# A change to a kernel

A Trainium2 kernel in Tile. Each change is traced through the code before it is run; then its result is given, and at the end why.

## The inputs

From the reference program:

~~~python
D_MODEL = 2048
BATCH = 1
SEQ = 256
DEPTH = 1
GRID_W = 64
D_MIX = D_MODEL
NH_A = 4
DH_A = D_MIX // 2 // NH_A
W_A = NH_A * DH_A
NH_B = 8
DH_B = (D_MIX - W_A) // NH_B
W_B = NH_B * DH_B
CHUNK = 64
WIN_ROWS_MAX = 8
WIN_COLS = 16
D_FF = ((8 * D_MODEL // 3 + 255) // 256) * 256
CONV_W = 3
N_MOD = 6
N_GATES = 4 * NH_A
IN_SIZES = (W_A, W_A, W_A, W_A, N_GATES, W_B, W_B, W_B)
IN_COLS = sum(IN_SIZES)
IN_SPLITS = tuple(int(s) for s in np.cumsum(IN_SIZES)[:-1])
EPS = 1e-6
DEPTH_2 = 2
N_MIXERS = 2
N_A = (DEPTH_2 + N_MIXERS - 1) // N_MIXERS
N_B = DEPTH_2 // N_MIXERS
NORM_EPS = 1e-6
SGU_BLOCK = 128
SGU_WIDTH = 2 * D_MODEL
SGU_GROUPS = 16
SGU_GROUP_DIM = SGU_WIDTH // SGU_GROUPS
MLA_HEADS = 16
Q_LORA_RANK = 448
KV_LORA_RANK = 512
QK_NOPE_DIM = 128
QK_ROPE_DIM = 64
V_HEAD_DIM = 128
MLA_WIDTH = MLA_HEADS * V_HEAD_DIM
ROPE_THETA = 10000.0
Q_BLOCK = 128
_drawn_inputs = setup_inputs
def setup_inputs(seed=0):
    out = dict(first_inputs(seed))
    for name, value in second_inputs(seed + 1).items():
        if name != "x":
            out[name + "_2"] = value
    return out
def setup_inputs(seed=0):
    import zlib
    import numpy as np
    out = dict(_drawn_inputs(seed))
    spreads = {}
    factors = {'g_norm1': 8.0,
     'g_head_a': 8.0,
     'rpb': 8.0,
     'g_norm2': 8.0,
     'conv_b': 8.0,
     'ada_b_2': 3.246,
     'post_g_2': 2.752,
     'sgu_norm_g_2': 6.012,
     'sgu_b_s_2': 5.077,
     'mla_q_norm_g_2': 8.0,
     'mla_kv_norm_g_2': 3.817}
    for name, (base, spread) in spreads.items():
        noise = np.random.default_rng([zlib.crc32(name.encode()), seed]).standard_normal(out[name].shape)
        drawn = base * np.exp(spread * noise) if base else spread * noise
        out[name] = __import__('jax').numpy.asarray(drawn.astype(out[name].dtype))
    for name, factor in factors.items():
        out[name] = (out[name] * factor).astype(out[name].dtype)
    return out
~~~

## The kernel

This version passes the check below. Parts that the changes do not touch are left out, as marked.

~~~python
import itertools
from contextlib import ExitStack
import numpy as np
import concourse.bass as bass
import concourse.tile as tile
from concourse import mybir
from concourse._compat import with_exitstack
F32 = mybir.dt.float32
F32R = mybir.dt.float32r
AF = mybir.ActivationFunctionType
ALU = mybir.AluOpType
AX = mybir.AxisListType
PSUM = bass.MemoryType.PSUM
P = 128
S = 256
NB = 2
D = 2048
KD = D // P
DFF = 5632
KF = DFF // P
NCOL = 1024
KSUB = 2
UNITS = ((0, 1), (1, 1)) + tuple((k, 2) for k in range(2, 16, 2))
CHUNKS = ((0, 1), (1, 1), (2, 2), (4, 2), (6, 4), (10, 6))
LOOK = 2
DIRECT = 10
PIN = True
FILL = 0.0
DELAY = 1
AHEAD = 3
QUICK = 0
HELD = 3
SPLITTERS = ("EngineType.DVE", "EngineType.Activation")
MORE = 1
ZB = 4
ZFROM = 2
ZSTEPS = 2
EXACT = lambda i, gi: i // 2 % 4 == 0
EPS = 1e-6
EXP_SET = "natural_log_exp_and_others"
C_ID, C_UP, C_LO, C_WIN, C_COS, C_SIN, C_REV, C_ALL = 0, 128, 256, 384, 448, 512, 576, 704
class Pinned:
    def __init__(self, tc, engine, state):
        self.tc, self.engine, self.state = tc, engine, state
    def __getattr__(self, name):
        f = getattr(self.engine, name)
        def call(*args, **kw):
            traced = self.tc.nc.cur_bb.bb.instructions
            n = len(traced)
            r = f(*args, **kw)
            if self.state["on"]:
                last = self.state["last"]
                for i in traced[n:]:
# ... lines 54 to 56 left out
                    if key in last:
                        self.tc.add_manual_dep(i, last[key], ORDER, reason="order")
# ... lines 59 to 62 left out
ORDER = mybir.DependencyInfo(mybir.DependencyClass.NoSync, mybir.DependencyReason.DATA)
def constants():
# ... lines 65 to 73 left out
    c[:, C_WIN:C_WIN + 64] = np.tile(np.where(inside, 0.0, 1e30), (2, 1))
# ... lines 75 to 81 left out
def net(ctx: ExitStack, tc: tile.TileContext, I, out: bass.AP, until=None):
    nc = tc.nc
    pin = {"on": False, "after": False, "engines": None, "last": {}}
    V, A, T, SY, G = (Pinned(tc, e, pin) for e in (nc.vector, nc.scalar, nc.tensor, nc.sync, nc.gpsimd))
    def pinned(on, after=False, engines=None):
        pin.update(on=on, after=after, engines=engines)
    def pool(name, bufs=1, stack=ctx, **kw):
        return stack.enter_context(tc.tile_pool(name=name, bufs=bufs, **kw))
# ... lines 90 to 93 left out
    def mm_bank():
        return ps.tile([P, 512], F32, tag="mm", name="mm", bufs=4)
    def at_bank():
        return ps.tile([P, 512], F32, tag="at", name="at", bufs=2)
    def ms_bank():
        return ps.tile([P, 512], F32, tag="ms", name="ms", bufs=2)
    def small(n, tag, bufs=4):
        return sm.tile([P, n], F32, tag=tag, name=tag, bufs=bufs)
    st_pool = [None]
    def stage8():
        return st_pool[0].tile([P, NB, NCOL], F32, tag="b8", name="b8", bufs=1)
    def stage4():
        return st_pool[0].tile([P, NB, 512], F32, tag="b4", name="b4", bufs=2)
    def quarter(j, shape, name, dt=F32):
        return keep.tile(shape, dt, tag=f"q{j}", name=name, bufs=1)
    def w512(tag="w512", bufs=4):
        return sm.tile([P, 512], F32, tag=tag, name=tag, bufs=bufs)
    s1 = ctx.enter_context(ExitStack())
    s1m = pool("s1m", stack=s1)
    f8 = st_pool[0] = pool("f8", stack=s1)
    def slot(tag, shape, name, dt=F32):
        return f8.tile(shape, dt, tag=tag, name=name, bufs=1)
    A.preload_act_table_set(EXP_SET)
    cst = keep.tile([P, C_ALL], F32, name="cst")
    vecT = keep.tile([P, 352 + 32], F32, name="vecT")
    x = keep.tile([P, NB, D], F32, name="x")
    ones = keep.tile([P, P], F32, name="ones")
    mhalf = keep.tile([P, 8], F32, name="mhalf")
    adaT = keep.tile([P, 12, KD], F32, name="adaT")
    biasT = keep.tile([P, 12, KD], F32, name="biasT")
    cond = keep.tile([P, 2 * KD], F32, name="cond")
    mods = keep.tile([P, 5, KD], F32, name="mods")
    ident = cst[:, C_ID:C_ID + P]
    flip = cst[:, C_REV:C_REV + P]
    ones_r = keep.tile([P, P], F32R, name="ones_r")
    V.memset(ones, 1.0)
    V.tensor_copy(ones_r, ones)
    V.memset(mhalf, -0.5)
    rows = slot("f0", [P, 16, P], "rows")
    brows = rows[0:96, 4:6]
    G.memset(rows[:, 0:4], 0.0)
    SY.dma_start(out=rows[0:16, 3, :], in_=I["c"].rearrange("o (k p) -> (o k) p", p=P))
    SY.dma_start(out=rows[16:32, 3, :], in_=I["c_2"].rearrange("o (k p) -> (o k) p", p=P))
    SY.dma_start(out=cst, in_=I["cst"])
    def fm(name, row0, blk, n, width=P, src=None):
        src = I[name] if src is None else src
        SY.dma_start(out=rows[row0:row0 + n, blk, 0:width], in_=src)
    flat = lambda n, p=P: I[n].rearrange("o (k p) -> (o k) p", p=p)
    def load_first():
        SY.dma_start(out=brows[:, 0, :], in_=flat("b_ada"))
        fm("g_norm1", 0, 0, 16, src=flat("g_norm1"))
        fm("g_norm2", 16, 0, 16, src=flat("g_norm2"))
        fm("pre_g_2", 32, 0, 32, src=flat("pre_g_2"))
        fm("g_head_a", 64, 0, 8, src=flat("g_head_a"))
    def load_second():
        SY.dma_start(out=brows[:, 1, :], in_=flat("ada_b_2"))
        cw = I["conv_w"][0].rearrange("j (k p) -> (j k) p", p=P)
        fm("cw", 0, 1, 128, src=cw[0:128])
        fm("cw", 0, 2, 4, src=cw[128:132])
        fm("cb", 4, 2, 44, src=flat("conv_b"))
    def load_third():
        fm("pg", 48, 2, 32, src=flat("post_g_2"))
        fm("ng", 80, 2, 16, src=I["sgu_b_s_2"][0])
        fm("kv", 96, 2, 4, src=flat("mla_kv_norm_g_2"))
        fm("qn", 100, 2, 4, width=112, src=flat("mla_q_norm_g_2", 112))
    def transpose_first():
        pt = ms_bank()
        T.transpose(pt[:, 0:96], brows[:, 0, :], ident[0:96, 0:96])
        T.transpose(pt[:, 96:168], rows[0:72, 0, :], ident[0:72, 0:72])
        V.tensor_copy(biasT[:, 0:6, :].rearrange("p s k -> p (s k)"), pt[:, 0:96])
        V.tensor_copy(vecT[:, 0:72], pt[:, 96:168])
    def transpose_rest():
        pt = ms_bank()
        T.transpose(pt[:, 0:96], brows[:, 1, :], ident[0:96, 0:96])
        T.transpose(pt[:, 96:224], rows[:, 1, :], ident)
        T.transpose(pt[:, 224:328], rows[0:104, 2, :], ident[0:104, 0:104])
        V.tensor_copy(biasT[:, 6:12, :].rearrange("p s k -> p (s k)"), pt[:, 0:96])
        V.tensor_copy(vecT[:, 112:344], pt[:, 96:328])
    def vec(r0, n, blk=0):
        base = (0, 112, 240)[blk] + r0
        return vecT[:, base:base + n]
    pc = ms_bank()
    T.transpose(pc[:, 0:32], rows[0:32, 3, :], ident[0:32, 0:32])
    cT = small(32, "s32")
    V.tensor_copy(cT, pc[:, 0:32])
    e32 = small(32, "s32")
    A.activation(e32, cT, AF.Exp, scale=-1.0)
    V.tensor_scalar(out=e32, in0=e32, scalar1=1.0, scalar2=None, op0=ALU.add)
    V.reciprocal(e32, e32)
    V.tensor_mul(cond, cT, e32)
    def raw_tile():
        return wp.tile([P, KSUB * NCOL], F32, tag="raw", name="raw", bufs=4)
    ada_sets = [("w_ada", 0, j, 0) for j in range(6)] + [("ada_w_2", l, j, 16) for l in range(2) for j in range(3)]
    def ada_products(sets, c0, width, new_raw):
        wn, l, j, k0 = ada_sets[sets[0]]
        ns = len(sets)
        acc = wp.tile([P, NCOL], F32, tag="acc", name="acc", bufs=2)[:, 0:ns * width]
        kpp = KSUB * NCOL // (ns * width)
        src = I[wn][l, :, j * D:(j + ns) * D].rearrange("(k p) (s n) -> p k s n", p=P, s=ns)[:, :, :, c0:c0 + width]
        for kp in range(KD // kpp):
            raw = new_raw()
            for s in range(ns):
                SY.dma_start(out=raw.rearrange("p (k s n) -> p k s n", k=kpp, s=ns)[:, :, s],
                             in_=src[:, kp * kpp:(kp + 1) * kpp, s])
            for k in range(kpp):
                kb = kp * kpp + k
                cs = cond[:, k0 + kb:k0 + kb + 1]
                rk = raw[:, k * ns * width:(k + 1) * ns * width]
                if kb == 0:
                    V.tensor_scalar(out=acc, in0=rk, scalar1=cs, scalar2=None, op0=ALU.mult)
                else:
                    V.scalar_tensor_tensor(out=acc, in0=rk, scalar=cs, in1=acc, op0=ALU.mult, op1=ALU.add)
                if kb < KD - 1:
                    yield "load" if k == kpp - 1 else "product"
        return acc
    def ada_fold(acc):
        pf = ms_bank()
        nb = acc.shape[1] // P
        for b in range(nb):
            T.matmul(pf[:, b:b + 1], lhsT=acc[:, b * P:(b + 1) * P], rhs=ones[:, 0:1], start=True, stop=True)
        return pf[:, 0:nb]
    def ada_store(pf, sets, c0):
        ns, s0 = len(sets), sets[0]
        nb = pf.shape[1] // ns
        cs = slice(c0 // P, c0 // P + nb)
        V.tensor_tensor(out=adaT[:, s0:s0 + ns, cs], in0=pf.rearrange("p (s n) -> p s n", s=ns),
                        in1=biasT[:, s0:s0 + ns, cs], op=ALU.add)
    def ada_unit(si, c0):
        steps = ada_products([si], c0, NCOL, raw_tile)
        while True:
            try:
                if next(steps) == "load":
                    yield
            except StopIteration as done:
                ada_store(ada_fold(done.value), [si], c0)
                yield
                return
    def ada_gen():
        for si in range(2, len(ada_sets)):
            for half in range(2):
                yield from ada_unit(si, half * NCOL)
    ada = ada_gen()
    ada_state = {"done": 0, "credit": 0.0}
    def ada_step():
        try:
            next(ada)
            ada_state["done"] += 1
        except StopIteration:
            pass
    def ada_until(nsets):
        while ada_state["done"] < (nsets - 2) * 16:
            ada_step()
    def stage(total, rate, first=5.0, last=7.0):
        ada_state.update(rate=rate, at=0.0, first=first, last=total - last, credit=0.0)
    def tick(amount):
        ada_state["at"] += amount
        if ada_state["first"] <= ada_state["at"] <= ada_state["last"]:
            ada_state["credit"] += amount * ada_state["rate"]
            while ada_state["credit"] >= 1.0:
                ada_state["credit"] -= 1.0
                ada_step()
    def per_load(nn):
        return 4 if nn <= 512 else 2
    def load_piece(W, ks, i, m, n0, nn):
        r0, pr = ks[i]
        raw = raw_tile()[0:pr, 0:m * nn]
        SY.dma_start(out=raw.rearrange("p (k n) -> p k n", k=m),
                     in_=W[r0:r0 + m * pr, n0:n0 + nn].rearrange("(k p) n -> p k n", p=pr))
        return raw
    more = {"pool": None, "bufs": 0}
    turns = itertools.count()
    def split(src):
        pr, n = src.shape
        turn = next(turns) % (3 + more["bufs"])
        pl, tg, bufs = (wp, "", 3) if turn < 3 else (more["pool"], "x", more["bufs"])
        hi = pl.tile([P, NCOL], F32R, tag="hi" + tg, name="hi", bufs=bufs)[0:pr, 0:n]
        lo = pl.tile([P, NCOL], F32R, tag="lo" + tg, name="lo", bufs=bufs)[0:pr, 0:n]
        A.copy(hi, src)
        V.tensor_tensor(out=lo, in0=src, in1=hi.bitcast(F32), op=ALU.subtract)
        return hi, lo
    def products(hi, lo, kb0, acts, nn, nb, banks, first, last, toks=range(NB)):
        pr = hi.shape[0]
        for b in toks:
            bs = slice(b * P, (b + 1) * P)
            for k, (xh, xl) in enumerate(acts):
                for w, a, st, sp in ((hi, xh, kb0 + k == first, False), (lo, xh, False, False),
                                     (hi, xl, False, kb0 + k == last)):
                    for c in range(nn // nb):
                        T.matmul(banks[b][c][:, 0:nb], lhsT=a[0:pr, bs], rhs=w[:, k * nn + c * nb:k * nn + (c + 1) * nb],
                                 start=st, stop=sp)
    def products_direct(w, kb0, acts, nn, nb, banks, first, last):
        pr = w.shape[0]
        for b in range(NB):
            for k, a in enumerate(acts):
                for c in range(nn // nb):
                    T.matmul(banks[b][c][:, 0:nb], lhsT=a[0:pr, b * P:(b + 1) * P],
                             rhs=w[:, k * nn + c * nb:k * nn + (c + 1) * nb], start=kb0 + k == first, stop=kb0 + k == last)
    def new_banks(nn, nb):
        return [[mm_bank() for _ in range(nn // nb)] for _ in range(NB)]
    def side_banks():
        return [[at_bank()] for _ in range(NB)]
    def stream_steps(W, ks, groups, lhs, evac, exact=None, opens=False, closes=None):
        last = len(ks) - 1
        for gi, (n0, nn, nb) in enumerate(groups):
# ... lines 298 to 335 left out
            yield
    def stream(*args, **kw):
        for _ in stream_steps(*args, **kw):
            pass
    def kblocks(rows_, p=P):
        return [(i * p, p) for i in range(rows_ // p)]
    def cgroups(c0, n, width=512, nb=512):
        return [(c0 + i * width, width, nb) for i in range(n // width)]
    def split_lhs(spool, srcT, order=None, pair=None):
        have = {}
        def get(i, gi):
            if i % 2 == 0:
                kb = order[i] if order else i
                if pair is None:
                    h = spool.tile([P, 2, S], F32R, tag="sh", name="sh", bufs=3)
                    l = spool.tile([P, 2, S], F32R, tag="sl", name="sl", bufs=3)
# ... lines 352 to 360 left out
    def row_bc(cols, dst):
        n = cols.shape[1]
        ch = sm.tile([P, 2, n], F32R, tag="ch", name="ch", bufs=2)
        V.tensor_copy(ch[:, 0], cols)
        V.tensor_tensor(out=ch[:, 1], in0=cols, in1=ch[:, 0].bitcast(F32), op=ALU.subtract)
        for c in range(0, n, 4):
            pt = ms_bank()
            for part in range(2):
                dg = sm.tile([P, 512], F32R, tag="w512", name="dg", bufs=4)
# ... lines 370 to 374 left out
    def row_load(src, n0, n, dst):
        SY.dma_start(out=dst, in_=bass.AP(tensor=src.tensor, offset=n0, ap=[[0, P], [1, n]]))
    def rsqrt_mean(dst, sums, n, width):
        V.tensor_scalar(out=dst, in0=sums, scalar1=1.0 / n, scalar2=EPS, op0=ALU.mult, op1=ALU.add)
        G.tensor_tensor(out=dst, in0=dst, in1=mhalf[:, 0:width], op=ALU.pow)
    def ssq_acc(src, acc):
        j = w512("junk", 1)
        A.activation(j[:, 0:src.shape[-1]], src, AF.Square, accum_out=acc)
    def fold(parts):
        s = small(1, "s1", 8)
        V.tensor_reduce(out=s, in_=parts, axis=AX.X, op=ALU.add)
        return s
    def rsqrt_of(parts, t):
        r = small(1, "rt", 8)
        rsqrt_mean(r, fold(parts[:, t * 4:t * 4 + 4]), D, 1)
        return r
    H = [[None, None], [None, None]]
    def new_half(f):
        for part in range(2):
            H[part][f] = quarter(2 * part + f, [P, 8, S], "h", F32R)
    def h_part(part, kb, n=1):
        return H[part][kb // 8][:, kb % 8:kb % 8 + n, :]
    def h_scaled(k0, rs):
        xs = sm.tile([P, NB, 512], F32, tag="xs", name="xs", bufs=2)
        for t, r in rs.items():
            V.tensor_scalar(out=xs[:, t, :], in0=x[:, t, k0 * P:(k0 + 4) * P], scalar1=r, scalar2=None, op0=ALU.mult)
        return xs
    def h_store(kb, n, ts, pt, a, b):
        w = len(ts) * P
        ht = w512()
        for k in range(n):
            A.activation(ht[:, k * w:(k + 1) * w], pt[:, k * w:(k + 1) * w], AF.Identity,
                         scale=a[:, kb + k:kb + k + 1], bias=b[:, kb + k:kb + k + 1])
        h3 = ht.rearrange("p (k s) -> p k s", k=n)
        c = slice(ts[0] * P, (ts[-1] + 1) * P)
        hh, hl = h_part(0, kb, n)[:, :, c], h_part(1, kb, n)[:, :, c]
        V.tensor_copy(hh, h3)
        V.tensor_tensor(out=hl, in0=h3, in1=hh.bitcast(F32), op=ALU.subtract)
    def h_first(t, r, a, b):
        if t == 0:
            new_half(0)
        for k0 in range(0, KD // 2, 4):
            xs = h_scaled(k0, {t: r})
            pt = ms_bank()
            for k in range(4):
                T.transpose(pt[:, k * P:(k + 1) * P], xs[:, t, k * P:(k + 1) * P], ident)
            pinned(t == 0 and k0 == 0, engines=SPLITTERS)
            h_store(k0, 4, (t,), pt, a, b)
            pinned(False)
    def h_second(rs, a, b):
        new_half(1)
        for k0 in range(KD // 2, KD, 4):
            xs = h_scaled(k0, dict(enumerate(rs)))
            for k in range(0, 4, 2):
                h_store(k0 + k, 2, range(NB), transpose_pair(xs, k * P), a, b)
    def scale_plus_one(dst, sc, g):
        V.scalar_tensor_tensor(out=dst, in0=sc, scalar=1.0, in1=g, op0=ALU.add, op1=ALU.mult)
    def evac_tm(banks, dst, nb=512, scale=None):
        for t in range(NB):
            for c, bk in enumerate(banks[t]):
                d = dst[:, t, c * nb:(c + 1) * nb]
                if scale is not None:
                    A.mul(d, bk[:, 0:nb], scale)
                elif c % 2:
                    V.tensor_copy(d, bk[:, 0:nb])
                else:
                    A.copy(d, bk[:, 0:nb])
    def transpose_pair(src, col, width=P, perm=None):
        pt = ms_bank()
        for k in range(2):
            for t in range(NB):
                T.transpose(pt[0:width, k * S + t * P:][:, :P], src[:, t, col + k * width:][:, :width], perm or ident)
        return pt
    def finish(t):
        with ExitStack():
            for b in range(NB):
                SY.dma_start(out=out[0, b * P:(b + 1) * P, :], in_=t[:, b, :])
    raws = [0]
    def head_raw():
        raws[0] += 1
        return slot(f"h{raws[0] % 3}", [P, KSUB * NCOL], "hraw")
    hf = slot("h3", [P, 8, S], "hf")
    for f in range(2):
        new_half(f)
    r1 = small(2, "r1", 1)
    def load_x():
        for t in range(NB):
            SY.dma_start(out=x[:, t, :], in_=I["x"][0, t * P:(t + 1) * P, :])
        load_first()
    def square_x():
        parts = small(8, "ssq")
        for t in range(NB):
            for c in range(4):
                ssq_acc(x[:, t, c * 512:(c + 1) * 512], parts[:, t * 4 + c:t * 4 + c + 1])
        s2_ = small(2, "s2")
        V.tensor_reduce(out=s2_, in_=parts.rearrange("p (t c) -> p t c", t=NB), axis=AX.X, op=ALU.add)
        rsqrt_mean(r1, s2_, D, 2)
    def unit_cost(ui):
        return 16 * (0.1 + UNITS[ui][1] * 0.27)
    accs = {}
    def unit_products(ui):
        k0, kn = UNITS[ui]
        accs[ui] = yield from ada_products([0, 1], k0 * P, kn * P, head_raw)
    def unit_scaled(ui):
        k0, kn = UNITS[ui]
        xs = sm.tile([P, NB, 256], F32, tag="xs", name="xs", bufs=2)
        for t in range(NB):
            V.tensor_scalar(out=xs[:, t, 0:kn * P], in0=x[:, t, k0 * P:(k0 + kn) * P], scalar1=r1[:, t:t + 1],
                            scalar2=None, op0=ALU.mult)
        return xs
    def unit_folds(ui, xs):
        k0, kn = UNITS[ui]
        pf = ada_fold(accs.pop(ui))
        pt = ms_bank()
        for k in range(kn):
            for t in range(NB):
                T.transpose(pt[:, k * S + t * P:][:, :P], xs[:, t, k * P:(k + 1) * P], ident)
        return pf, pt
    def unit_modulates(ui, pf, pt):
        k0, kn = UNITS[ui]
        qs = slice(k0, k0 + kn)
        ada_store(pf, [0, 1], k0 * P)
        scale_plus_one(mods[:, 0, qs], adaT[:, 1, qs], vec(0, 16)[:, qs])
        h3 = hf[:, k0 % 8:k0 % 8 + kn, :] if k0 < DIRECT else w512().rearrange("p (k s) -> p k s", k=2)[:, 0:kn]
        for k in range(kn):
            A.activation(h3[:, k, :], pt[:, k * S:(k + 1) * S], AF.Identity,
                         scale=mods[:, 0, k0 + k:k0 + k + 1], bias=adaT[:, 0, k0 + k:k0 + k + 1])
        A.copy(h_part(0, k0, kn), h3)
        return h3
    def unit_ends(ui, h3):
        k0, kn = UNITS[ui]
        V.tensor_tensor(out=h_part(1, k0, kn), in0=h3, in1=h_part(0, k0, kn).bitcast(F32), op=ALU.subtract)
    W = I["w_in"][0]
    env = {}
    SLOTS = {"vb": "f0", "va": "f0", "qaT": "f1", "kaT": "h0", "catA": "h0", "catB": "h1", "kbT": "h2", "hA": "h2",
             "qbT": "h3"}
    def fm_tile(name):
        if name not in env:
            env[name] = slot(SLOTS[name], [P, 8, S], name)
        return env[name]
    def tm_tile(name):
        return slot(SLOTS[name], [P, NB, NCOL], name)
    def lhs_h(i, gi):
        return h_part(0, i)[:, 0], h_part(1, i)[:, 0]
    def to_fm(st, name, first, n, scale=None, perm=None):
        dstT = fm_tile(name)
        for k in range(0, n, 2):
            pt = transpose_pair(st, k * P, perm=perm)
            dst = dstT[:, first + k:first + k + 2, :].rearrange("p k s -> p (k s)")
            if scale is not None:
                A.mul(dst, pt, scale)
            else:
                (A.copy if k % 4 else V.tensor_copy)(dst, pt)
    def evac_fm(name, first=0):
        def go(gi, n0, banks):
            st = stage4()
            evac_tm(banks, st)
            to_fm(st, name, first + 4 * gi, 4)
        return go
    QS_B = -P ** -0.5
    pinned(PIN)
    first = unit_products(0)
    while next(first) != "load":
        pass
    next(first)
    load_x()
    for _ in first:
        pass
    square_x()
    transpose_first()
    second = unit_products(1)
    for _ in range(AHEAD):
        next(second)
    xs0 = unit_scaled(0)
    scaled = {1: unit_scaled(1)}
    unit_ends(0, unit_modulates(0, *unit_folds(0, xs0)))
    kb_s = [stage4(), stage4()]
    qk_s = slot("f1", [P, 2, NB, 512], "qk")
    qb_s, ka_s = qk_s[:, 0], qk_s[:, 1]
    vb_s = []
    def vb_tile():
        if not vb_s:
            vb_s.append(tm_tile("vb"))
        return vb_s[0]
    def kb_done():
        for c in range(2):
            to_fm(kb_s[c], "kbT", 4 * c, 4)
    sets = {"A": [(5136, NCOL, lambda c: kb_s[c], kb_done),
                  (4624, 512, lambda c: qb_s, lambda: to_fm(qb_s, "qbT", 4, 4, QS_B, flip))],
            "B": [(6160, NCOL, lambda c: vb_tile()[:, :, c * 512:(c + 1) * 512], lambda: None),
                  (1024, 512, lambda c: ka_s, lambda: to_fm(ka_s, "kaT", 0, 4))]}
    slots = []
    for ci, (k0, kn) in enumerate(CHUNKS):
        for turn, s_ in enumerate("BA" if ci % 2 else "AB"):
            opens = turn == 1 or ci == 0
            closes = turn == 0 or ci == len(CHUNKS) - 1
            for g, (n0, nn, dst, done) in enumerate(sets[s_]):
                per, u = per_load(nn), per_load(nn) // KSUB
                for i in range(k0, k0 + kn, per):
                    m = min(per, k0 + kn - i)
                    for kk in range(0, m, u):
                        ku = min(u, m - kk)
                        slots.append(dict(g=(s_, g), n0=n0, nn=nn, dst=dst, done=done, i=i, m=m, kk=kk, ku=ku,
                                          first=k0 if opens else -1, last=k0 + kn - 1 if closes else -1,
                                          opens=opens and i + kk == k0, closes=closes and i + kk + ku == k0 + kn,
                                          final=ci == len(CHUNKS) - 1, cost=ku * nn / NCOL))
    raw_of, hl_of, banks_of, parked = {}, {}, {}, set()
    def convert(j):
        if j < len(slots):
            s = slots[j]
            if s["kk"] == 0:
                raw_of[s["g"]] = load_piece(W, kblocks(D), s["i"], s["m"], s["n0"], s["nn"])
            src = raw_of[s["g"]][:, s["kk"] * s["nn"]:(s["kk"] + s["ku"]) * s["nn"]]
            hl_of[j] = src if s["i"] < DIRECT else split(src)
    def park(s):
        for t in range(NB):
            for c, bk in enumerate(banks_of[s["g"]][t]):
                d = s["dst"](c)[:, t, :]
                if s["g"] in parked:
                    V.tensor_tensor(out=d, in0=d, in1=bk, op=ALU.add)
                else:
                    A.copy(d, bk)
        parked.add(s["g"])
        if s["final"]:
            s["done"]()
    due = [min(j for j, s in enumerate(slots) if s["i"] + s["kk"] + s["ku"] > k0) - 3 for k0, _ in UNITS]
    started, current, tails, spent = 2, (1, second), [], AHEAD * unit_cost(1) / 16
    for j in range(LOOK):
        convert(j)
    load_second()
    load_third()
    for j, s in enumerate(slots):
        def finish_tails():
            for tail in tails:
                ui, stage_, v = tail
                if stage_ == 1:
                    tail[1:] = [2, unit_modulates(ui, *v)]
                elif stage_ == 2:
                    unit_ends(ui, v)
                    tail[1:] = [3, None]
                    if ui == 1:
                        transpose_rest()
        pace = 0.0
        for u in range(1, len(UNITS)):
            todo = sum(unit_cost(q) for q in range(1, u + 1)) - spent
            room = sum(q["cost"] for q in slots[j:max(due[u], j) + 1])
            pace = max(pace, todo / room)
        direct = s["i"] < DIRECT
        busy_ = (0.0 if direct else 1.2 * s["cost"]) + (2.5 * s["cost"] if j and slots[j - 1]["closes"] else 0) + 0.6 * len(tails)
        budget = max(pace * s["cost"], FILL * (s["cost"] * (5.8 if direct else 4.4) - busy_)) - 0.05
        ended = []
        todo_ = [lambda: convert(j + LOOK), finish_tails]
        while budget > 0 and (started < len(UNITS) or current):
            if current is None:
                current = (started, unit_products(started))
                scaled[started] = unit_scaled(started)
                started += 1
            ui, steps = current
            if next(steps, "end") == "end":
                ended.append(ui)
                current = None
            if todo_:
                todo_.pop(0)()
            budget -= unit_cost(ui) / 16
            spent += unit_cost(ui) / 16
        for f in todo_:
            f()
        tails = [t for t in tails if t[1] < 3]
        if s["opens"]:
            banks_of[s["g"]] = side_banks() if s["g"][1] else new_banks(s["nn"], 512)
        kb = s["i"] + s["kk"]
# ... lines 646 to 649 left out
        else:
            products(*w, kb, [lhs_h(kb + k, 0) for k in range(s["ku"])], *ends)
        for ui in ended:
            if ui < len(UNITS) - QUICK:
                tails.append([ui, -DELAY, None])
            else:
                unit_ends(ui, unit_modulates(ui, *unit_folds(ui, scaled.pop(ui))))
        for tail in tails:
            if tail[1] == 0:
                tail[1:] = [1, unit_folds(tail[0], scaled.pop(tail[0]))]
            elif tail[1] < 0:
                tail[1] += 1
        if s["closes"]:
            if s["final"] and s["g"][0] == "B":
                pinned(True, engines=("EngineType.SP",))
            park(s)
    pinned(False)
    vb = vb_tile()
    stage(48, 1.07, 1.0, 2.0)
    rpb = I["rpb"]
    kbT, qbT, catB = env["kbT"], env["qbT"], fm_tile("catB")
    def neighbours(h):
        pinned(h >= 4, True)
        bt = s1m.tile([P, 6, 64], F32, tag="w256", name="bt", bufs=3)
        for half in range(2):
            SY.dma_start(out=bt[half * 64:half * 64 + 64],
                         in_=bass.AP(tensor=rpb.tensor, offset=(h * 15 + 5 - half) * 31 - 48,
                                     ap=[[1, 64], [31, 6], [1, 64]]))
        V.tensor_tensor(out=bt, in0=cst[:, C_WIN:C_WIN + 64].unsqueeze(1).to_broadcast([P, 6, 64]), in1=bt,
                        op=ALU.subtract)
        pinned(False)
        sc = at_bank()
        for b in range(NB):
            T.matmul(sc[:, b * S:(b + 1) * S], lhsT=qbT[:, h, b * P:(b + 1) * P], rhs=kbT[:, h, :], start=True, stop=True)
        sb = w512()
        mx = small(2, "mx")
        sr = small(2, "sr")
        for b in range(NB):
            bs = slice(b * S, (b + 1) * S)
            V.tensor_tensor_reduce(out=sb[:, bs], in0=sc[:, bs],
                                   in1=bt[:, 2 - 2 * b:6 - 2 * b, :].rearrange("p a c -> p (a c)"),
                                   scale=1.0, scalar=3e38, op0=ALU.add, op1=ALU.min, accum_out=mx[:, b:b + 1])
            A.activation(sb[:, bs], sb[:, bs], AF.Exp, scale=-1.0, bias=mx[:, b:b + 1], accum_out=sr[:, b:b + 1])
        V.reciprocal(sr, sr)
        pp = at_bank()
        for b in range(NB):
            bs = slice(b * S, (b + 1) * S)
            V.tensor_scalar(out=sb[:, bs], in0=sb[:, bs], scalar1=sr[:, b:b + 1], scalar2=None, op0=ALU.mult)
            for s in range(NB):
                T.transpose(pp[:, s * S + b * P:][:, :P], sb[:, b * S + s * P:][:, :P], flip)
        pT = w512()
        A.copy(pT, pp)
        po = at_bank()
        for s in range(NB):
            T.matmul(po[:, 0:S], lhsT=vb[:, s, h * P:(h + 1) * P], rhs=pT[:, s * S:(s + 1) * S],
                     start=s == 0, stop=s == 1)
        V.tensor_copy(catB[:, h, :], po[:, 0:S])
    for h in range(4, 8):
        neighbours(h)
    bg = keep.tile([P, 16], F32, name="bg")
    gt = keep.tile([P, NB, 4, 4], F32, name="gt")
    SY.dma_start(out=bg, in_=bass.AP(tensor=I["b_gates"].tensor, offset=0, ap=[[0, P], [1, 16]]))
    def evac_gates(gi, n0, banks):
# ... lines 713 to 722 left out
        if gi == 1:
            to_fm(st, "qbT", 0, 4, QS_B, flip)
    stream(W, kblocks(D), cgroups(4096, 528, 264, 264), lhs_h, evac_gates)
    def gate_prep():
        f = gt[:, :, 1::2, :]
        li = gt[:, :, 0::2, :]
        sh = lambda t: t.rearrange("p (t d h) -> p t d h", t=NB, d=2)
        lf = keep.tile([P, 16], F32, name="lf")
        bc = keep.tile([P, 16], F32, name="bc")
        gs = keep.tile([P, 16], F32, name="gs")
        em = keep.tile([P, 16], F32, name="em")
        a = small(16, "s16")
        V.scalar_tensor_tensor(out=sh(a), in0=f, scalar=-1.0, in1=f, op0=ALU.mult, op1=ALU.max)
        A.activation(a, a, AF.Exp, scale=-1.0)
        A.activation(a, a, AF.Ln, bias=1.0)
        V.scalar_tensor_tensor(out=sh(lf), in0=f, scalar=0.0, in1=sh(a), op0=ALU.min, op1=ALU.subtract)
        up, lo = cst[:, C_UP:C_UP + P], cst[:, C_LO:C_LO + P]
        pb = ms_bank()
        col = lambda t, d: slice((t * 2 + d) * 4, (t * 2 + d) * 4 + 4)
        T.matmul(pb[:, col(0, 0)], lhsT=up, rhs=lf[:, col(0, 0)], start=True, stop=True)
        T.matmul(pb[:, col(1, 0)], lhsT=ones, rhs=lf[:, col(0, 0)], start=True, stop=False)
# ... lines 744 to 753 left out
        ncm = s1m.tile([4, 2, S], F32, name="ncm")
        pt = ms_bank()
        for d in range(2):
            cur = sm.tile([4, 2 * S], F32, tag="w512", name="scan", bufs=4)
# ... lines 758 to 761 left out
            while k < S:
                nxt = sm.tile([4, 2 * S], F32, tag="w512", name="scan", bufs=4)
# ... lines 764 to 766 left out
                cur = nxt
                k *= 2
            for t in range(NB):
                T.transpose(pt[:, col(t, d)], cur[:, off + t * P:off + (t + 1) * P], ident[0:4, 0:4])
            V.tensor_scalar(out=ncm[:, d, :], in0=cur[:, off:off + S], scalar1=-1.0, scalar2=None, op0=ALU.mult)
        V.tensor_tensor(out=em, in0=bc, in1=pt[:, 0:16], op=ALU.add)
        A.activation(em, em, AF.Exp, scale=-1.0)
        return gs, ncm, em
    gs, ncm, em = gate_prep()
    for h in range(4):
        neighbours(h)
    stream(W, kblocks(D), [(1536, 512, 512)], lhs_h, evac_fm("kaT", 4))
    stream(W, kblocks(D), cgroups(0, NCOL), lhs_h, evac_fm("qaT"))
    kaT, qaT = env["kaT"], env["qaT"]
    va = tm_tile("va")
    stream(W, kblocks(D), cgroups(2048, NCOL), lhs_h,
           lambda gi, n0, bk: evac_tm(bk, va[:, :, gi * 512:(gi + 1) * 512]))
    hA = tm_tile("hA")
    hs = keep.tile([P, 4, NB], F32, name="hs")
    rh = keep.tile([P, 4, NB], F32, name="rh")
    for h in range(4):
        nbc = at_bank()
        for d in range(2):
            T.matmul(nbc[:, d * S:(d + 1) * S], lhsT=ident[0:4, h:h + 1].to_broadcast([4, P]), rhs=ncm[:, d, :], start=True, stop=True)
        sT = at_bank()
        for s in range(NB):
            for k in range(2):
                T.matmul(sT[:, s * S:(s + 1) * S], lhsT=kaT[:, 2 * h + k, s * P:(s + 1) * P], rhs=qaT[:, 2 * h + k, :],
                         start=k == 0, stop=k == 1)
        pm = {}
        for d in range(2):
            for s in range(NB):
                full = d == s
                t0, tn = (0, S) if full else (s * P, P)
                e = s1m.tile([P, 384], F32, tag="w256", name="e", bufs=3)
# ... lines 802 to 809 left out
                p_ = s1m.tile([P, S], F32, tag="pm", name="pm", bufs=4)
# ... lines 811 to 815 left out
        num = sm.tile([P, NB, 2, 256], F32, tag="xs", name="num", bufs=2)
        den = small(4, "den").rearrange("p (t d) -> p t d", t=NB)
        pd = ms_bank()
        for t in range(NB):
            for d in range(2):
                src = [s for s in range(NB) if (d, s, t) in pm]
                for i, s in enumerate(src):
                    T.matmul(pd[:, 2 * t + d:2 * t + d + 1], lhsT=pm[d, s, t], rhs=ones[:, 0:1], start=i == 0,
                             stop=i == len(src) - 1)
        V.tensor_copy(den.rearrange("p t d -> p (t d)"), pd[:, 0:4])
        for t in range(NB):
            pn = ms_bank()
            for d in range(2):
                src = [s for s in range(NB) if (d, s, t) in pm]
                for i, s in enumerate(src):
                    T.matmul(pn[:, d * 256:(d + 1) * 256], lhsT=pm[d, s, t], rhs=va[:, s, h * 256:(h + 1) * 256],
                             start=i == 0, stop=i == len(src) - 1)
            A.copy(num[:, t].rearrange("p d e -> p (d e)"), pn)
        q = sm.tile([P, NB, 2], F32, tag="q4", name="q4", bufs=2)
# ... lines 835 to 844 left out
    def evac_oa(gi, n0, banks):
# ... lines 846 to 855 left out
        for k in range(0, 4, 2):
            pt = transpose_pair(st, k * P)
            for j in range(2):
                kb = 4 * gi + k + j
                A.mul(catA[:, kb, :], pt[:, j * S:(j + 1) * S], vec(64 + kb, 1))
    stream(W, kblocks(D), cgroups(3072, NCOL), lhs_h, evac_oa)
    catA = env["catA"]
    if until == "cat":
        for b, cx in enumerate((catA, catB)):
            SY.dma_start(out=out[0, b * P:(b + 1) * P, :], in_=cx.rearrange("p k s -> p (k s)"))
        return
# ... lines 867 to 881 left out
    def flat8(t):
        return t.rearrange("p t n -> p (t n)")
    def reordered(W_, order):
        return [(kb * P, P) for kb in order]
    order = list(range(8, 16)) + list(range(8))
    parts = small(8, "ssq")
    def cat_pair(kb):
        return (catA if kb < 8 else catB)[:, kb % 8:kb % 8 + 2, :]
    def pair_slot(j):
        t = slot(("f0", "f1", "h3")[j % 3], [P, 2, 4, S], "pair", F32R)
        return t[:, 0, 0:2], t[:, 1, 0:2]
    get = split_lhs(None, cat_pair, order, pair_slot)
    gate = quarter(1, [P, D], "gate")
    W = I["w_out"][0]
    def gates_ready(gi, n0, banks, ts=range(NB)):
        if gi == 0:
            ada_until(3)
            row_bc(adaT[:, 2], gate)
        residual(gate, parts)(gi, n0, banks, ts)
    rs = []
    def block_ends(t):
        if t == 0:
            ada_until(5)
            scale_plus_one(mods[:, 1], adaT[:, 4], vec(16, 16))
        rs.append(rsqrt_of(parts, t))
        h_first(t, rs[t], mods[:, 1], adaT[:, 3])
    def exact(i, gi):
        kb = order[i]
        return (catA if kb < 8 else catB)[:, kb % 8, :] if EXACT(i, gi) else None
    stream(W, reordered(W, order), cgroups(0, D), get, gates_ready, exact, closes=block_ends)
# ... lines 912 to 919 left out
    glu = glu_p.tile([P, KF, S], F32, name="glu")
# ... lines 921 to 941 left out
    def evac_u(gi, n0, banks):
        nch = len(banks[0])
        st = stage4()
        evac_tm(banks, st)
        for k in range(0, 4 * nch, 2):
            fb = n0 // P + k
            pt = transpose_pair(st, k * P)
            gl = glu[:, fb:fb + 2, :].rearrange("p k s -> p (k s)")
            V.tensor_tensor(out=gl, in0=gl, in1=pt, op=ALU.mult)
    W = I["w_up"][0]
    ff_groups = lambda c0: cgroups(c0, DFF)
    stream(W, kblocks(D), ff_groups(DFF), lhs_h, evac_g, opens=True)
# ... lines 954 to 967 left out
        def evac_down(gi, n0, banks, ts=range(NB)):
            if gi == 0:
                ada_until(6)
                row_bc(adaT[:, 5], gate)
            residual(gate, parts, parts2, gfin)(gi, n0, banks, ts)
# ... lines 973 to 1000 left out
    SW = 4096
    s1 = ctx.enter_context(ExitStack())
    sg = pool("sg", stack=s1)
    v = sg.tile([P, NB, SW], F32, name="v")
    wsT = sg.tile([P, 16, P], F32, name="wsT")
    stats = sg.tile([P, NB, 8, 6], F32, name="stats")
    s2 = s1.enter_context(ExitStack())
    st_pool[0] = pool("st3", stack=s2)
    def spatial_weights():
        ws = stage8().rearrange("p t n -> p (t n)").rearrange("p (g s) -> p g s", g=16)
        SY.dma_start(out=ws, in_=I["sgu_w_s_2"][0].rearrange("g t s -> t g s"))
        pinned(True, True)
        G.memset(ws[0:64, :, 64:128], 0.0)
        pinned(False)
        for g in range(0, 16, 4):
            pt = ms_bank()
            for j in range(4):
                T.transpose(pt[:, j * P:(j + 1) * P], ws[:, g + j, :], ident)
            A.copy(wsT[:, g:g + 4, :].rearrange("p g t -> p (g t)"), pt)
    def evac_v(gi, n0, banks):
        for t in range(NB):
            n = n0 - SW
            A.activation(v[:, t, n:n + 512], banks[t][0], AF.Gelu)
            V.bn_stats(out=stats[:, t, n // 512, :], in_=v[:, t, n:n + 512])
        if gi == 0:
            spatial_weights()
    W = I["sgu_w_in_2"][0]
    stream(W, kblocks(D), cgroups(SW, SW), lhs_h, evac_v, opens=True)
# ... lines 1029 to 1036 left out
    for hf in range(2):
        ng = flat8(stage8())
        row_load(I["sgu_norm_g_2"], hf * D, D, ng)
        for t in range(NB):
            for c in range(4):
# ... lines 1042 to 1050 left out
                for j in range(2):
                    A.activation(vc[:, j * 256:(j + 1) * 256], pt[:, j * 256:(j + 1) * 256], AF.Identity,
                                 bias=bsT[:, n // 256 + j:n // 256 + j + 1])
    def evac_mul(func, c0):
        def go(gi, n0, banks):
            for t in range(NB):
                for c, bk in enumerate(banks[t]):
                    n = n0 - c0 + c * 512
                    o = w512()
                    A.activation(o, bk, func)
                    V.tensor_tensor(out=v[:, t, n:n + 512], in0=v[:, t, n:n + 512], in1=o, op=ALU.mult)
        return go
# ... lines 1063 to 1075 left out
        def go(gi, n0, banks, ts=range(NB)):
            if gi == 0:
                ada_until(nsets)
                gm = small(16, "gm", 2)
                V.tensor_tensor(out=gm, in0=gsrc, in1=psrc, op=ALU.mult)
                row_bc(gm, gp)
            for t in ts:
                for c, bk in enumerate(banks[t]):
                    n = n0 + c * 512
                    ssq_acc(bk, sums[:, t * 4 + n // 512:t * 4 + n // 512 + 1])
                    V.tensor_tensor(out=yb[t][:, n:n + 512], in0=bk, in1=gp[:, n:n + 512], op=ALU.mult)
        def end(t, sums_x):
            ry = rsqrt_of(sums, t)
            for c in range(4):
                xc = x[:, t, c * 512:(c + 1) * 512]
                V.scalar_tensor_tensor(out=xc, in0=yb[t][:, c * 512:(c + 1) * 512], scalar=ry, in1=xc,
                                       op0=ALU.mult, op1=ALU.add)
                if sums_x is not None:
                    ssq_acc(xc, sums_x[:, t * 4 + c:t * 4 + c + 1])
                else:
                    SY.dma_start(out=out[0, t * P:(t + 1) * P, c * 512:(c + 1) * 512], in_=xc)
# ... lines 1097 to 1105 left out
        def sgu_ends(t):
            end(t, parts)
            if t == 0:
                ada_until(11)
                scale_plus_one(mods[:, 3], adaT[:, 10], vec(48, 16))
            rs.append(rsqrt_of(parts, t))
            h_first(t, rs[t], mods[:, 3], adaT[:, 9])
# ... lines 1113 to 1122 left out
    oT = ml.tile([P, 16, S], F32, name="oT")
    krT = ml.tile([P, 2, S], F32, name="krT")
    mk = ml.tile([P, S], F32, name="mk")
    cos = cst[:, C_COS:C_COS + 64].rearrange("p (b i) -> p b i", b=NB)
    sin = cst[:, C_SIN:C_SIN + 64].rearrange("p (b i) -> p b i", b=NB)
    def rope(dst, src):
        n = src.shape[2]
        cb = cos.unsqueeze(2).to_broadcast([P, NB, n, 32])
        sb = sin.unsqueeze(2).to_broadcast([P, NB, n, 32])
        a, b = src[:, :, :, 0:32], src[:, :, :, 32:64]
        for half, (f0, f1, op) in enumerate(((cb, sb, ALU.subtract), (sb, cb, ALU.add))):
            tmp = ml.tile([P, NB, 2, 32], F32, tag="rope", name="rope", bufs=2)
            tn, d = tmp[:, :, 0:n, :], dst[:, :, :, half * 32:(half + 1) * 32]
            V.tensor_tensor(out=d, in0=a, in1=f0, op=ALU.mult)
            V.tensor_tensor(out=tn, in0=b, in1=f1, op=ALU.mult)
            V.tensor_tensor(out=d, in0=d, in1=tn, op=op)
    cqhl = ml.tile([P, 2, 4, S], F32R, name="cqhl")
    ckhl = ml.tile([P, 2, 4, S], F32R, name="ckhl")
    def evac_lat(gi, n0, banks):
# ... lines 1142 to 1144 left out
        if gi == 0:
            env["lat"] = lat.tile([P, NB, NCOL], F32, name="lat")
# ... lines 1147 to 1158 left out
        kr2 = lat.tile([P, NB, P], F32, name="kr2")
# ... lines 1160 to 1180 left out
    def evac_z(gi, n0, banks):
        st = stage4()
        for t in range(NB):
            A.activation(st[:, t, :], banks[t][0], AF.Silu)
        for k in range(0, 4, 2):
            pt = transpose_pair(st, k * P)
            kb = (n0 - 1024) // P + k
            o2 = oT[:, kb:kb + 2, :].rearrange("p k s -> p (k s)")
            if kb < ZB:
                (A.copy if k % 4 else V.tensor_copy)(o2, pt)
            else:
                V.tensor_tensor(out=o2, in0=o2, in1=pt, op=ALU.mult)
# ... lines 1193 to 1195 left out
        stream(W_in, kblocks(D), cgroups(0, NCOL), lhs_h, evac_lat, opens=True)
    heads = pool("heads", stack=s2)
    stream(W_in, kblocks(D), cgroups(1024, ZB * P), lhs_h, evac_z)
    def lhs_of(hl_):
        return lambda i, gi: (hl_[:, 0, i, :], hl_[:, 1, i, :])
    QS = float(192 ** -0.5)
    A.preload_act_table_set(EXP_SET)
    def projections(hg):
        qT = heads.tile([P, 2, S], F32, tag="qT", name="qT", bufs=2)
        kT = heads.tile([P, 2, S], F32, tag="kT", name="kT", bufs=2)
        vv = heads.tile([P, NB, 2, P], F32, tag="vv", name="vv", bufs=2)
        qrT = heads.tile([P, S], F32, tag="qrT", name="qrT", bufs=2)
        def evac_q(gi, n0, banks):
# ... lines 1209 to 1212 left out
            qr = ml.tile([P, NB, 2, 64], F32, tag="qr", name="qr", bufs=1)
# ... lines 1214 to 1223 left out
        def evac_kv(gi, n0, banks):
            st = sm.tile([P, NB, 2, P], F32, tag="xs", name="kst", bufs=2)
            for t in range(NB):
                b4 = banks[t][0].rearrange("p (h e d) -> p h e d", h=2, e=2)
                A.copy(st[:, t], b4[:, :, 0, :])
                V.tensor_copy(vv[:, t], b4[:, :, 1, :])
            pt = ms_bank()
            for k in range(2):
                for t in range(NB):
                    T.transpose(pt[:, k * S + t * P:][:, :P], st[:, t, k, :], ident)
            A.copy(kT.rearrange("p k s -> p (k s)"), pt)
# ... lines 1235 to 1258 left out
    def turned(e):
        pp = at_bank()
        for i in range(3):
            T.transpose(pp[:, i * P:(i + 1) * P], e[:, i * P:(i + 1) * P], ident)
        pT = w512()
        A.copy(pT[:, 0:3 * P], pp[:, 0:3 * P])
        return pT
    def values(h, vv, pT):
        po = ms_bank()
        T.matmul(po[:, 0:S], lhsT=vv[:, 0, h % 2, :], rhs=pT[:, 0:S], start=True, stop=False)
        T.matmul(po[:, P:S], lhsT=vv[:, 1, h % 2, :], rhs=pT[:, S:3 * P], start=False, stop=True)
        if h < ZB:
            V.tensor_tensor(out=oT[:, h, :], in0=oT[:, h, :], in1=po[:, 0:S], op=ALU.mult)
        else:
            A.copy(oT[:, h, :], po[:, 0:S])
# ... lines 1274 to 1283 left out
        after = next(steps)
# ... lines 1285 to 1306 left out
_INS = ["x", "c", "w_ada", "b_ada", "g_norm1", "w_in", "b_gates", "g_head_a", "rpb", "w_out", "g_norm2", "w_up",
# ... lines 1308 to 1310 left out
def kernel(**inputs):
# ... lines 1312 to 1315 left out
    for name in _INS + ["cst"]:
        a = constants() if name == "cst" else np.ascontiguousarray(inputs[name])
        arrays[f"in_{name}_dram"] = a
        args[name] = nc.dram_tensor(f"in_{name}_dram", a.shape, mybir.dt.from_np(a.dtype), kind="ExternalInput").ap()
    o = nc.dram_tensor("out_0_dram", (1, S, D), F32, kind="ExternalOutput").ap()
# ... lines 1321 to 1325 left out
~~~

## The check

Each version is built for the chip and then run in the instruction-level simulator with its race detector on. The run must end, and the outputs must be finite and agree with the reference within bounds. A version can fail by a data race, a semaphore race, a deadlock, NaN or inf, wrong values, a read of memory that it has not written, or a refusal by the build. The simulator fills memory that was never written with NaN and refuses most reads of bytes that still belong to an earlier tile. Tile gives a tile its slot at its first write; tiles of one tag take their slots in the order in which the code first writes them, while other ready work may be reordered; a deadlock over slots is found when the kernel is built.

## Change 1, to the kernel above

~~~diff
--- before.py
+++ after.py
@@ -30,6 +30,7 @@
 AHEAD = 3
 QUICK = 0
 HELD = 3
+R0 = 1.25
 SPLITTERS = ("EngineType.DVE", "EngineType.Activation")
 MORE = 1
 ZB = 4
@@ -184,11 +185,11 @@
     def raw_tile():
         return wp.tile([P, KSUB * NCOL], F32, tag="raw", name="raw", bufs=4)
     ada_sets = [("w_ada", 0, j, 0) for j in range(6)] + [("ada_w_2", l, j, 16) for l in range(2) for j in range(3)]
-    def ada_products(sets, c0, width, new_raw):
+    def ada_products(sets, c0, width, new_raw, room=KSUB * NCOL):
         wn, l, j, k0 = ada_sets[sets[0]]
         ns = len(sets)
         acc = wp.tile([P, NCOL], F32, tag="acc", name="acc", bufs=2)[:, 0:ns * width]
-        kpp = KSUB * NCOL // (ns * width)
+        kpp = room // (ns * width)
         src = I[wn][l, :, j * D:(j + ns) * D].rearrange("(k p) (s n) -> p k s n", p=P, s=ns)[:, :, :, c0:c0 + width]
         for kp in range(KD // kpp):
             raw = new_raw()
@@ -449,10 +450,7 @@
         with ExitStack():
             for b in range(NB):
                 SY.dma_start(out=out[0, b * P:(b + 1) * P, :], in_=t[:, b, :])
-    raws = [0]
-    def head_raw():
-        raws[0] += 1
-        return slot(f"h{raws[0] % 3}", [P, KSUB * NCOL], "hraw")
+    raws = itertools.cycle([slot(f"h{2 * i}", [P, 2, NCOL], "hraw")[:, j, :] for i in range(2) for j in range(2)])
     hf = slot("h3", [P, 8, S], "hf")
     for f in range(2):
         new_half(f)
@@ -474,7 +472,7 @@
     accs = {}
     def unit_products(ui):
         k0, kn = UNITS[ui]
-        accs[ui] = yield from ada_products([0, 1], k0 * P, kn * P, head_raw)
+        accs[ui] = yield from ada_products([0, 1], k0 * P, kn * P, lambda: next(raws), NCOL)
     def unit_scaled(ui):
         k0, kn = UNITS[ui]
         xs = sm.tile([P, NB, 256], F32, tag="xs", name="xs", bufs=2)
@@ -551,6 +549,7 @@
     kb_s = [stage4(), stage4()]
     qk_s = slot("f1", [P, 2, NB, 512], "qk")
     qb_s, ka_s = qk_s[:, 0], qk_s[:, 1]
+    qa_s = slot("h1", [P, 2, NB, 512], "qa")
     vb_s = []
     def vb_tile():
         if not vb_s:
@@ -559,15 +558,19 @@
     def kb_done():
         for c in range(2):
             to_fm(kb_s[c], "kbT", 4 * c, 4)
-    sets = {"A": [(5136, NCOL, lambda c: kb_s[c], kb_done),
+    def qa_done():
+        for c in range(2):
+            to_fm(qa_s[:, c], "qaT", 4 * c, 4)
+    sets = {"C": [(0, NCOL, lambda c: qa_s[:, c], qa_done)],
+            "A": [(5136, NCOL, lambda c: kb_s[c], kb_done),
                   (4624, 512, lambda c: qb_s, lambda: to_fm(qb_s, "qbT", 4, 4, QS_B, flip))],
             "B": [(6160, NCOL, lambda c: vb_tile()[:, :, c * 512:(c + 1) * 512], lambda: None),
                   (1024, 512, lambda c: ka_s, lambda: to_fm(ka_s, "kaT", 0, 4))]}
     slots = []
     for ci, (k0, kn) in enumerate(CHUNKS):
-        for turn, s_ in enumerate("BA" if ci % 2 else "AB"):
-            opens = turn == 1 or ci == 0
-            closes = turn == 0 or ci == len(CHUNKS) - 1
+        for turn, s_ in enumerate("BAC" if ci % 2 else "CAB"):
+            opens = turn > 0 or ci == 0
+            closes = turn < 2 or ci == len(CHUNKS) - 1
             for g, (n0, nn, dst, done) in enumerate(sets[s_]):
                 per, u = per_load(nn), per_load(nn) // KSUB
                 for i in range(k0, k0 + kn, per):
@@ -665,7 +668,7 @@
             park(s)
     pinned(False)
     vb = vb_tile()
-    stage(48, 1.07, 1.0, 2.0)
+    stage(40, R0, 1.0, 2.0)
     rpb = I["rpb"]
     kbT, qbT, catB = env["kbT"], env["qbT"], fm_tile("catB")
     def neighbours(h):
@@ -776,7 +779,6 @@
     for h in range(4):
         neighbours(h)
     stream(W, kblocks(D), [(1536, 512, 512)], lhs_h, evac_fm("kaT", 4))
-    stream(W, kblocks(D), cgroups(0, NCOL), lhs_h, evac_fm("qaT"))
     kaT, qaT = env["kaT"], env["qaT"]
     va = tm_tile("va")
     stream(W, kblocks(D), cgroups(2048, NCOL), lhs_h,
~~~

### Trace

1. Diff hunks in order.
 - `R0 = 1.25`: a new constant, used only in `stage`.
 - `ada_products` gains `room=KSUB * NCOL`. `kpp = room // (ns * width)` sets how many k blocks one raw piece holds, hence the `wp` raw tile or head raw width.
 - `head_raw` (tags h0, h1, h2 in turn, a new tile per call) goes. `raws = itertools.cycle([slot(f"h{2 * i}", [P, 2, NCOL], "hraw")[:, j, :] ...])` replaces it, on tags h0 and h2.
 - `unit_products` passes `lambda: next(raws)` and `NCOL`.
 - `qa_s` takes tag h1, shape [P, 2, 2, 512].
 - `qa_done` and set "C" are new. Turns become "BAC" / "CAB", with new `opens` and `closes`. These touch mm banks, qaT (tag f1), and the slot list.
 - `stage(40, R0, 1.0, 2.0)`; the later qaT stream is removed.

2. Default `room`. `ada_unit` passes no `room`, so it gets 2048: ns = 1, width = 1024, kpp = 2, as before. It closes.

3. Shapes with `room` = 1024. Units 0 and 1 have kn = 1, so ns * width = 256, kpp = 4, 4 pieces. Units 2 to 8 have kn = 2, so 512, kpp = 2, 8 pieces. The view `raw.rearrange("p (k s n) -> p k s n", k=kpp, s=ns)` covers 4*2*128 = 1024 or 2*2*256 = 1024, exactly the width of one half. The last product is at kb = 15 in both cases and `acc` is returned after 16 products, so `unit_cost` keeps its count. The three `next(second)` calls meet products 0, 1, 2 of unit 1. Indices are sound.

4. How many tiles does the list make? The element expression contains the call to `slot`, and it is evaluated for each (i, j): (0,0), (0,1), (1,0), (1,1). `slot` is `f8.tile(shape, dt, tag=tag, name=name, bufs=1)`. So there are four tiles of 8 KiB per partition: X0 and X1 with tag h0, Y0 and Y1 with tag h2, each tag with one buffer. The cycle hands out X0[:,0], X1[:,1], Y0[:,0], Y1[:,1], then X0[:,0] again. The halves are therefore not two halves of one tile: they belong to different tiles that contend for one slot.

5. Unit 0 by hand. Piece 0 DMAs into X0, which takes the h0 slot at that first write. Piece 1 DMAs into X1, which needs the h0 slot. The slot is free once X0 is released, and the release depends on all accessors of X0. Question: are the accessors of X0 all done before piece 1? Unit 0 reads X0 only at kb 0 to 3, but the cycle comes back to it. Unit 1, piece 0 is the fifth `next(raws)`, so it is again a DMA into X0.

6. Could that later use simply run early? `pinned(PIN)` with PIN True is in force here; part of `call` is left out, so the queue edges it adds are not relied on. A cycle by data alone is looked for in unit 2. Units 0 and 1 use 4 + 4 pieces, so unit 2 starts at X0. Its pieces 0 to 7 are X0, X1, Y0, Y1, X0, X1, Y0, Y1. All products of the unit go through one `acc`: `V.scalar_tensor_tensor(out=acc, in0=rk, scalar=cs, in1=acc, ...)`.
 - Piece 4 (kb 8, 9) reads X0 and reads the `acc` left by kb 7.
 - That `acc` needs kb 2 and 3, which read X1 from piece 1.
 - Piece 1 of X1 needs X1 to own the slot, hence X0 released.
 - X0 released needs the piece 4 product that reads X0.
 The circle is closed by data dependencies and slot release alone, whatever order the scheduler prefers.

7. Can X1 take the slot before X0 instead? Tiles of one tag are first written in the code's order, so X0 is first. Even reversed, X1's release would need piece 5, which follows piece 4 on X0 through `acc`: the same circle. The pair Y0 and Y1 on h2 has the same circle through pieces 2, 3 and 6. A middle unit and the last (unit 8, again 8 pieces starting at X0) repeat it. The removed `head_raw` made a new tile per call, so each tile was released after its own few products; that is what the new list loses.

8. The `qa_s` slot. Tag h1 no longer holds any hraw. `qa_s` is 2*2*512*4 = 8192 bytes, equal to [P, 8, 256] F32. `catB` takes h1 only after `qa_done` has read `qa_s`, and nothing uses `qa_s` afterwards. This closes.

9. qaT on f1. `qa_done` writes `fm_tile("qaT")`, tag f1, where `qk_s` lives. The last chunk is ci = 5, "BAC": B final runs `to_fm(ka_s, ...)`, A final runs `to_fm(qb_s, ...)`, then C final writes qaT. The last `qk_s` reads precede qaT's first write, so no slot circle arises. `to_fm` puts the name in `env`, so `env["qaT"]` exists after the removed stream; both column halves, 0 to 3 and 4 to 7, are written.

10. Banks. Set C needs `new_banks(1024, 512)` = 4 mm banks, all of tag mm.
 - ci = 0, "CAB": C closes, A closes, B stays open with 4 mm and 2 at banks.
 - ci = 1, "BAC": B continues and parks, A opens and parks, C opens and stays.
 - ci = 2: C continues and parks, A opens and parks, B opens and stays.
 Each 4-bank group is parked before the next opens. `first` is k0 at opening and `last` is at the closing chunk; C's first park is an `A.copy` of banks, later ones add. At ci = 5 turn 0, B was left open by ci = 4, so it continues. This closes.

11. `stage(40, R0, 1.0, 2.0)` changes only when `ada_step` is called; `ada_until` still forces the needed sets before their readers. No wait is removed with the stream apart from its own.

12. Weighing. Slots, banks and values of set C hold up. The raw ring does not: two tiles per single-buffer tag are used alternately, and the `acc` chain ties each to the other. That circle is certain on every schedule and is met while slots are allotted at the build, before any value could be computed or raced. The forecast is a deadlock over slots h0 and h2.

Verdict before the run: it deadlocks (chance of passing: 4 in 100).

### Result

The version deadlocked.

~~~text
DeadlockException: Deadlock detected!
Tile hraw_102 (needed by I-118, InstDMACopy from kernel.py::51) is waiting for a slot of tag 'h0' of pool 'f8' (bufs=1); all of that tag's slots are held by hraw_101.
If the tiles on a line above must be live at the same time, raise bufs= for their tag or give some of them another tag.
  line 1323, in kernel: with tile.TileContext(nc, schedule_with_timeline_sim=True) as tc:
~~~

## Trying a fix

Step 4 found it and step 6 closes the circle: in pool 'f8' with bufs=1, hraw_102 is X1, whose load I-118 waits for tag 'h0', and hraw_101 is X0, which the cycle keeps live. The repair makes one tile per tag, before j is iterated.

~~~diff
--- before.py
+++ after.py
@@ -451,5 +451,6 @@
             for b in range(NB):
                 SY.dma_start(out=out[0, b * P:(b + 1) * P, :], in_=t[:, b, :])
-    raws = itertools.cycle([slot(f"h{2 * i}", [P, 2, NCOL], "hraw")[:, j, :] for i in range(2) for j in range(2)])
+    raw_pairs = [slot(f"h{2 * i}", [P, 2, NCOL], "hraw") for i in range(2)]
+    raws = itertools.cycle([pair[:, j, :] for pair in raw_pairs for j in range(2)])
     hf = slot("h3", [P, 8, S], "hf")
     for f in range(2):
~~~

Two tiles of 8 KiB now own h0 and h2, and reuse of a half waits only for the products of four pieces earlier, which precede it in the code. Both tiles stay live through unit 8, whose products come before kaT takes h0 and kbT takes h2 in the final parks. Tags and sizes are unchanged, so space holds. The remaining risk is a fault that the first deadlock hid, in the three-set order or in left-out code. Chance of passing: 86 in 100.

The patched version passed the check.

The pass confirms that two `hraw` tiles, each giving both of its halves to the cycle, clear the slots, and that no second fault shows in the check; the patched version was not run on a chip. The patch cures the fault, keeps the four-piece ring and set C whole, and gives up no part of the change. The three-set order and the new `stage` values passed only together with it, so no hunk is proven alone.

## Why change 1 failed

A tile keeps its slot until all its accessors are done, and tiles of one tag are first written in the order of the code. Before the change, `head_raw` made a new tile at each call, so each tile had only its own few products as readers and could be released before the tag's next tile was written.

On a chip. The build stops while the instructions are being ordered, so no program exists and nothing reaches a chip.

The trace in hindsight. The forecast was right, and by the real cause. Step 4 decided it by counting four `slot` calls on two single-buffer tags; step 6 closed the circle through `acc` within unit 2, without relying on the left-out lines of `call`. Steps 8 to 10, which closed the qa slot, qaT on f1 and the banks of set C, agree with the pass of the patched version, which leaves those lines unchanged.

To carry over. When a per-use tile call is replaced by a prebuilt cycle of views, count how many times the tile call is evaluated and compare the tiles per tag with `bufs`; two tiles of a `bufs=1` tag that are used alternately cannot both hold the slot.
